# A change to a kernel

A Trainium2 kernel in raw Bass. Each change is traced through the code before it is run; then its result is given, and at the end why.

## The inputs

From the reference program:

~~~python
D_MODEL = 1024
BATCH = 1
SEQ = 256
DEPTH = 2
N_A_LAYERS = DEPTH // 2
N_B_LAYERS = DEPTH - N_A_LAYERS
N_DENSE_LAYERS = (DEPTH + 1) // 2
N_MOE_LAYERS = DEPTH // 2
HGRN_EXPAND = 128
HGRN_HEADS = D_MODEL // HGRN_EXPAND
HGRN_DK = HGRN_EXPAND
HGRN_DV = D_MODEL // HGRN_HEADS
HGRN_CHUNK = 64
SWA_HEAD_DIM = 64
SWA_Q_HEADS = D_MODEL // SWA_HEAD_DIM
SWA_KV_HEADS = 4
SWA_GROUP = SWA_Q_HEADS // SWA_KV_HEADS
WINDOW = 128
REL_BUCKETS = 32
REL_MAX_DIST = 128
D_FF_DENSE = 2816
N_EXPERTS = 8
TOP_K = 2
D_FF_EXPERT = 3584
MOE_BLOCK = 256
NORM_EPS = 1e-6
kernel_name = 'hybrid_hgrn2_swa_yoco_moe'
_drawn_inputs = setup_inputs
def setup_inputs(seed: int = 0) -> dict:
    key = jax.random.key(seed)
    ks = jax.random.split(key, 24)
    D = D_MODEL
    f32 = jnp.float32
    def w(k, shape, fan_in):
        return jax.random.normal(k, shape, f32) * (fan_in ** -0.5)
    def gain(k, shape):
        return 1.0 + 0.05 * jax.random.normal(k, shape, f32)
    q_width = SWA_Q_HEADS * SWA_HEAD_DIM
    kv_width = 2 * SWA_KV_HEADS * SWA_HEAD_DIM
    return {
        'x': jax.random.normal(ks[0], (BATCH, SEQ, D), f32),
        'hgrn_w_in': w(ks[1], (N_A_LAYERS, D, 4 * D), D),
        'hgrn_lb': 0.1 * jax.random.normal(ks[2], (DEPTH + 1, D), f32),
        'hgrn_gnorm': gain(ks[3], (N_A_LAYERS, HGRN_DV)),
        'hgrn_w_out': w(ks[4], (N_A_LAYERS, D, D), D),
        'swa_w_q': w(ks[5], (N_B_LAYERS, D, q_width), D),
        'swa_q_gain': gain(ks[6], (N_B_LAYERS, SWA_HEAD_DIM)),
        'swa_sink': jax.random.normal(ks[7], (N_B_LAYERS, SWA_Q_HEADS), f32),
        'swa_w_o': w(ks[8], (N_B_LAYERS, q_width, D), q_width),
        'kv_norm': gain(ks[9], (D,)),
        'kv_w': w(ks[10], (D, kv_width), D),
        'k_gain': gain(ks[11], (SWA_HEAD_DIM,)),
        'rel_bias': 0.5 * jax.random.normal(ks[12], (REL_BUCKETS, SWA_Q_HEADS), f32),
        'attn_norm': gain(ks[13], (DEPTH, D)),
        'ffn_norm': gain(ks[14], (DEPTH, D)),
        'ffn_w_gate': w(ks[15], (N_DENSE_LAYERS, D, D_FF_DENSE), D),
        'ffn_w_up': w(ks[16], (N_DENSE_LAYERS, D, D_FF_DENSE), D),
        'ffn_w_down': w(ks[17], (N_DENSE_LAYERS, D_FF_DENSE, D), D_FF_DENSE),
        'moe_router': w(ks[18], (N_MOE_LAYERS, D, N_EXPERTS), D),
        'moe_w_gate': w(ks[19], (N_MOE_LAYERS, N_EXPERTS, D, D_FF_EXPERT), D),
        'moe_w_up': w(ks[20], (N_MOE_LAYERS, N_EXPERTS, D, D_FF_EXPERT), D),
        'moe_w_down': w(ks[21], (N_MOE_LAYERS, N_EXPERTS, D_FF_EXPERT, D), D_FF_EXPERT),
    }
def setup_inputs(seed=0):
    import zlib
    import numpy as np
    out = dict(_drawn_inputs(seed))
    spreads = {}
    factors = {}
    for name, (base, spread) in spreads.items():
        noise = np.random.default_rng([zlib.crc32(name.encode()), seed]).standard_normal(out[name].shape)
        drawn = base * np.exp(spread * noise) if base else spread * noise
        out[name] = jnp.asarray(drawn.astype(out[name].dtype))
    for name, factor in factors.items():
        out[name] = (out[name] * factor).astype(out[name].dtype)
    return out
~~~

## The kernel

This version passes the check below. Parts that the changes do not touch are left out, as marked.

~~~python
import math
from contextlib import ExitStack
import numpy as np
import concourse.bass as bass
from concourse import mybir
P = 128
D = 1024
KT = D // P
T = 256
TT = T // P
HEADS, HD = 8, 128
CH = 64
NCH = T // CH
QH, KVH, AD = 16, 4, 64
# ... lines 15 to 17 left out
FF = 2816
# ... lines 19 to 26 left out
N_IN, N_OUT, N_FF, N_DOWN, N_K, N_Q, N_V, N_O = 16, 4, 2 * FF // 256, FF // 256, 1, 4, 1, 4
C_OUT = N_IN
C_FF = C_OUT + N_OUT
C_DOWN = C_FF + N_FF
C_KV = C_DOWN + N_DOWN
# ... lines 32 to 34 left out
C_MOE = C_O + N_O
CAP, GRPS, GTOK = 96, 3, 32
SUPERS = ((0, 512), (2048, 384))
# ... lines 38 to 67 left out
def build_program(nc, a, out):
# ... lines 69 to 71 left out
    MUL, ADD, SUB = ALU.mult, ALU.add, ALU.subtract
    def plain(ap):
        return ap.bitcast(f32)
# ... lines 75 to 78 left out
    for part in (1, 0, 2, 3):
# ... lines 80 to 85 left out
    for half in range(2):
# ... lines 87 to 90 left out
    def up_source(e, i):
        sup, half, kt = i // (2 * KT), i // KT % 2, i % KT
        at, n = SUPERS[sup]
# ... lines 94 to 102 left out
    with ctx:
# ... lines 104 to 111 left out
        ht_hi = sb(ctx, "ht_hi", [P, KT, T], f32r)
        ht_lo = sb(ctx, "ht_lo", [P, KT, T], f32r)
# ... lines 114 to 131 left out
        ssq = sb(ctx, "ssq", [P, 32])
        rstd = sb(ctx, "rstd", [P, 32])
# ... lines 134 to 145 left out
        qT = sb(s, "qT", [P, HEADS, T])
        gT = sb(s, "gT", [P, HEADS, T])
        eT = sb(s, "eT", [P, HEADS, T])
        q_from = [sb(s, f"q_from{j}", [P, HEADS, NCH - 1 - j, CH]) for j in range(NCH - 1)]
        val = sb(s, "val", [P, TT, D])
        og = sb(s, "og", [P, TT, D])
# ... lines 152 to 218 left out
        which = sb(ctx, "which", [P, E + 1])
# ... lines 220 to 226 left out
        banks = [ctx.enter_context(nc.psum_tensor(f"bank{i}", [P, 512], f32)) for i in range(8)]
        turn = banks[6:8]
# ... lines 229 to 239 left out
        dve_own = sem("dve_own")
        pool_own = sem("pool_own")
        turned = sem("turned")
        turn_hi = sem("turn_hi")
        turn_free = sem("turn_free")
        eps_ready = sem("eps_ready")
        rstd_ready = sem("rstd_ready")
        root_ready = sem("root_ready")
# ... lines 248 to 250 left out
        proj_free = sem("proj_free")
# ... lines 252 to 283 left out
        y_ready = sem("y_ready")
        o_done = sem("o_done")
        sq_ready = sem("sq_ready")
        ssq_ready = sem("ssq_ready")
# ... lines 288 to 337 left out
        block = ctx.enter_context(nc.Block())
        def proj_bank(c):
            return banks[c % 4] if c < 12 else banks[4 + c % 2]
        def split_view(buf, c, width):
            return buf[:, c % SPLIT, :].rearrange("p (k c) -> p k c", c=width)
        def up_slot(i):
# ... lines 344 to 349 stand in the diff
        FRESH_1 = [banks[4], banks[5], banks[2], banks[3]]
        FRESH_2 = {(0, 0): banks[6], (0, 1): banks[7], (1, 0): banks[4], (1, 1): banks[5]}
        LO_FFN, LO_KV, LO_Q = 4, 8, 12
        END_BANKS = [banks[1], banks[2], banks[5], banks[0]]
        TURN0 = TURN_ATT
        H_MOE = 8
# ... lines 356 to 365 left out
        def _(sp):
            for t in range(TT):
                sp.dma_start(h[:, t, :], a["x"][0][P * t:P * t + P, :]).then_inc(x_loaded[t], 16)
            loads = [
                (const[:, K_HOT:K_END], a["shape_constants"][:, K_HOT:K_END]),
                (rel[:, :], a["rel_bias"]),
                (gain_row[:, :], a["ffn_norm"][1:2, :].to_broadcast([P, D])),
                (gnorm[:, :], a["hgrn_gnorm"][0:1, :].to_broadcast([P, HD])),
# ... lines 374 to 377 left out
            for c, src in enumerate(stream):
# ... lines 379 to 381 left out
                if c == C_FF + 4:
# ... lines 383 to 440 left out
        def _(pool):
# ... lines 442 to 456 left out
            pool.wait_ge(proj_free, N_IN - 8)
            for t in range(TT):
                g = og[:, t, :].rearrange("p (h e) -> p h e", e=HD)
                nc.gpsimd.tensor_tensor(g, g, gnorm[:, :].unsqueeze(1).to_broadcast([P, HEADS, HD]), MUL).then_inc(og_ready, 1)
            inverse_root(2)
            inverse_root(3)
            for t in range(TT):
# ... lines 464 to 472 left out
                then(nc.gpsimd.tensor_scalar(mine, tok_sum[:, 3, t:t + 1], 1.0 / D, EPS, MUL, ADD))
# ... lines 474 to 491 left out
            for t in range(TT):
                for i in range(2):
                    at = bass.IndirectOffsetOnAxis(ap=early_slot[:, t, i:i + 1], axis=0)
                    nc.gpsimd.indirect_dma_start(out=early[:, t, i, :], out_offset=None, in_=slot_rows, in_offset=at).then_inc(fetched[t][i], 16)
# ... lines 496 to 504 left out
        def _(act):
            own = [0]
            nxt = [0]
            ta = [0]
# ... lines 509 to 512 left out
            def round_chunk(c, slot_raw, raw_count, slot):
# ... lines 514 to 516 left out
                nc.scalar.activation(w_hi[:, slot, :], raw[:, slot_raw, :], ACT.Copy).then_inc(hi_ready, 1)
            def round_to(c_last):
                while nxt[0] <= c_last:
                    c = nxt[0]
                    round_chunk(c, c % RAW, 16 * (c // RAW + 1), c % SPLIT)
                    nxt[0] += 1
            def head_roots(at, n, width, count):
                act.wait_ge(ssq_ready, count)
                nc.scalar.activation(rstd[:, at:at + n], ssq[:, at:at + n], ACT.Sqrt, bias=eps[:, :], scale=1.0 / width).then_inc(root_ready, 1)
            def norm_stats(i, tiles=range(TT)):
                for t in tiles:
                    if i:
                        act.wait_ge(h_part, 4 * (i - 1) + 2 * t + 2)
                    spare = hidT[0][:, 0:2, :, :].rearrange("p g m t -> p (g m t)") if i == 3 else xs[:, t, :]
                    nc.scalar.activation(spare, h[:, t, :], ACT.Square, accum_out=tok_sum[:, i, t:t + 1]).then_inc(stats_ready, 1)
            def fresh_round(hi, gain_at, turned_at, group):
                t, half = group
                act.wait_ge(fresh_turned, turned_at + 2 * t + half + 1)
                for k in range(4):
                    kt = 4 * half + k
# ... lines 537 to 549 stand in the diff
                             (vecs[16:24, :], a["kv_norm"].rearrange("(r c) -> r c", c=P)),
                             (vecs[24:48, :], a["hgrn_lb"].rearrange("l (r c) -> (l r) c", c=P))):
                act.dma_start(dst, src).then_inc(vecs_loaded, 16)
            act.dma_start(const[:, P:K_HOT], a["shape_constants"][:, P:K_HOT]).then_inc(consts_loaded, 16)
            act.wait_ge(eps_ready, 1)
            nc.scalar.activation(warm[:, :], eps[:, :], ACT.Square)
            act.wait_ge(x_loaded[0], 16)
            norm_stats(0, [0])
            def round_x(pairs):
                for u in pairs:
                    act.wait_ge(fresh_turned, u + 1)
                    for k in range(2):
                        kt = 2 * u + k
                        ins = nc.scalar.activation(ht_hi[:, kt, :], FRESH_1[u][:, T * k:T * k + T], ACT.Copy,
                                                   scale=cols[:, kt:kt + 1])
                    ins.then_inc(fresh_hi, 1)
            half_chunk = lambda buf, part: buf[:, 0, 1024 * part:1024 * part + 1024]
            act.wait_ge(turn_free, 1)
            round_x((0, 1))
            act.wait_ge(first_full, 16)
            nc.scalar.activation(half_chunk(w_hi, 0), half_chunk(raw, 0), ACT.Copy).then_inc(first_hi, 1)
            round_x((2, 3))
            act.wait_ge(raw_full[0], 16)
            nc.scalar.activation(half_chunk(w_hi, 1), half_chunk(raw, 1), ACT.Copy).then_inc(hi_ready, 1)
            nxt[0] = 1
            round_to(LEAD - 1)
# ... lines 576 to 579 left out
            ta[0] += 3
            flatT = lambda buf: buf[:, :, :].rearrange("p h t -> p (h t)")
            for c in range(N_IN):
                round_to(c + LEAD)
# ... lines 584 to 590 left out
                bank = proj_bank(c)
                part, i = divmod(c, 4)
                if part == 0:
# ... lines 594 to 596 left out
                elif part >= 2:
                    dst = val if part == 2 else og
                    for t in range(TT):
                        ins = nc.scalar.activation(dst[:, t, 256 * i:256 * i + 256], bank[:, 256 * t:256 * t + 256],
                                                   ACT.Copy if part == 2 else ACT.Silu, scale=tok_rstd[:, 0, t:t + 1])
                    ins.then_inc(proj_free, 1)
                if c == 4:
                    act.wait_ge(f_ready, HEADS)
                    nc.scalar.activation(flatT(gT), flatT(fT), ACT.Ln).then_inc(ln_ready, 1)
                if c == 8:
                    act.wait_ge(rel_ready, 1)
                    nc.scalar.activation(flatT(eT), flatT(gT), ACT.Exp).then_inc(exp_ready, 1)
                if c == 10:
                    act.wait_ge(q_scaled, 1)
                    nc.scalar.activation(flatT(eT), flatT(gT), ACT.Exp, scale=-1.0).then_inc(expk_ready, 1)
                    act.wait_ge(decays, 1)
                    nc.scalar.activation(dec[:, :, :], dec[:, :, :], ACT.Exp).then_inc(dec_ready, 1)
            blocks = ROWS // P
# ... lines 615 to 629 stand in the diff
                fresh_round(ht_hi, 16, 4, group)
            norm_stats(1, [1])
            round_to(C_FF + 1)
            for b in range(FF // 256):
                g = C_FF + 2 * b
                round_to(g + LEAD)
                act.wait_ge(gate_scaled, b + 1)
                nc.scalar.activation(ff_silu[:, b % 2, :], ff_silu[:, b % 2, :], ACT.Silu).then_inc(silu_ready, 1)
                round_to(g + 1 + LEAD)
                act.wait_ge(hid_ready, b + 1)
                nc.scalar.activation(mid_hi[:, 2 * b:2 * b + 2, :], ff_hid[:, b % 2, :].rearrange("p (k t) -> p k t", k=2),
                                     ACT.Copy).then_inc(mid_rounded, 1)
            round_to(C_KV)
# ... lines 643 to 645 left out
            round_to(C_Q)
            for j, group in enumerate(GROUPS):
                act.wait_ge(fresh_lo, LO_KV + j + 1)
                fresh_round(ht_hi, 8, 8, group)
# ... lines 650 to 654 left out
            round_to(C_Q + 1)
            act.wait_ge(chunk_used, C_KV + 1)
            act.wait_ge(rstd_ready, 3)
            for t in range(TT):
                mine = tok_rstd[:, 2, t:t + 1]
                keys = banks[0][:, 256 * t:256 * t + 256]
                nc.scalar.activation(kk[:, t, :], keys, ACT.Copy, scale=mine).then_inc(kv_out, 1)
                nc.scalar.activation(ksq[:, t, :], keys, ACT.Square, scale=mine).then_inc(kv_out, 1)
            round_to(C_Q + 2)
            head_roots(0, TT * KVH, AD, 4 + 1)
            ta[0] += TT
            def query_roots(half):
                for t in range(TT):
# ... lines 668 to 671 left out
                    nc.scalar.activation(xs[:, t, 512 * half:512 * half + 512], banks[2 + 2 * half + t][:, :],
                                         ACT.Square, scale=tok_rstd[:, 2, t:t + 1]).then_inc(sq_ready, 1)
                head_roots(QH * half, QH, AD, 4 + 1 + TT * (half + 1))
            round_to(C_Q + 3)
            query_roots(0)
            round_to(C_O)
            query_roots(1)
            round_to(C_O + 1)
            ta[0] += 4
            def att_round(g):
                use = ta[0] + 4 * g + 3
                act.wait_ge(turned, use + 1)
                nc.scalar.activation(ht_hi[:, 2 * g:2 * g + 2, :],
                                     turn[use % 2][:, :].rearrange("p (k t) -> p k t", k=2), ACT.Copy).then_inc(turn_hi, 1)
            for g in range(KVH):
# ... lines 687 to 699 left out
                if g == 0:
                    act.wait_ge(chunk_used, C_V + 1)
                    for t in range(TT):
                        nc.scalar.activation(vt[:, t, :], banks[1][:, 256 * t:256 * t + 256], ACT.Copy,
                                             scale=tok_rstd[:, 2, t:t + 1]).then_inc(kv_out, 1)
            att_round(KVH - 2)
            round_to(C_O + 3)
            att_round(KVH - 1)
            ta[0] += 4 * KVH
            assert ta[0] == TURN_ATT
            round_to(C_MOE - 1)
            def rows_copy(group):
                t, half = group
                act.wait_ge(raw_turned, 2 * t + half + 1)
                nc.scalar.activation(hnT[:, 4 * half:4 * half + 4, P * t:P * t + P],
                                     RAW_TURN[group][:, :].rearrange("p (k t) -> p k t", k=4), ACT.Copy).then_inc(rows_turned_act, 1)
# ... lines 716 to 722 left out
            nc.scalar.activation(xs[:, 1, :], xs[:, 1, :], ACT.Copy, scale=tok_rstd[:, 3, 1:2]).then_inc(hn_ready[1], 1)
# ... lines 724 to 726 left out
            assert ta[0] == TURN0 and nxt[0] == C_MOE
            act.wait_ge(routed, 1)
            n_items = act.value_load(items[0:1, 16:17], min_val=E, max_val=MAX_ITEMS)
            with act.Fori(0, n_items) as n:
                for sup, (_, w) in enumerate(SUPERS):
                    act.wait_ge(up_used, n * N_UP + (2 * sup + 1) * KT)
# ... lines 733 to 737 left out
                nc.scalar.activation(yb[:, 0:512], banks[6][0:CAP, :], ACT.Copy)
                nc.scalar.activation(yb[0:GTOK, 768:1024], banks[6][CAP:P, 0:256], ACT.Copy)
                nc.scalar.activation(yb[GTOK:2 * GTOK, 768:1024], banks[6][CAP:P, 256:512], ACT.Copy).then_inc(yb_ready, 1)
# ... lines 741 to 746 left out
        def _(dve):
            own = [0]
            nxt = [0]
            td = [0]
# ... lines 751 to 754 left out
            def rest_chunk(c, slot_raw, slot):
                dve.wait_ge(hi_ready, c + 1)
                nc.vector.tensor_tensor(w_lo[:, slot, :], raw[:, slot_raw, :], plain(w_hi[:, slot, :]), SUB).then_inc(split_ready, 1)
# ... lines 758 to 762 left out
            def fresh_rest(hi, lo, gain_at, lo_at, group):
                t, half = group
                dve.wait_ge(fresh_hi, lo_at + 2 * t + half + 1)
                for k in range(4):
                    kt = 4 * half + k
                    ins = nc.vector.scalar_tensor_tensor(
                        out=lo[:, kt, P * t:P * t + P], in0=FRESH_2[group][:, P * k:P * k + P],
                        scalar=cols[:, gain_at + kt:gain_at + kt + 1], in1=plain(hi[:, kt, P * t:P * t + P]), op0=MUL, op1=SUB)
                ins.then_inc(fresh_lo, 1)
# ... lines 772 to 785 stand in the diff
                if len(dst.shape) == 3:
                    src = src.rearrange("p (a b) -> p a b", a=dst.shape[1])
                nc.vector.tensor_copy(dst, src).then_inc(turn_free, 1)
                td[0] += 1
            def add_part(c, done, group, bank, scale):
                t, half = group
                if group == (1, 1):
                    dve.wait_ge(chunk_used, c + 1)
                else:
                    dve.wait_ge(part_done, done + 2 * t + half + 1)
                part = h[:, t, 512 * half:512 * half + 512]
                if scale is None:
                    nc.vector.tensor_tensor(part, part, bank[:, :], ADD).then_inc(h_part, 1)
                else:
                    nc.vector.scalar_tensor_tensor(out=part, in0=bank[:, :], scalar=scale, in1=part, op0=MUL, op1=ADD).then_inc(h_part, 1)
            rounded = [0]
            nc.vector.memset(eT[:, 0, 0:P], 0.0).then_inc(blank_ready, 1)
            nc.vector.memset(eps[:, :], EPS).then_inc(eps_ready, 1)
            turn_copy(cols[:, 0:16], 16)
            dve.wait_ge(turn_free, 1)
            def rest_x(pairs):
                for u in pairs:
                    dve.wait_ge(fresh_hi, u + 1)
                    for k in range(2):
                        kt = 2 * u + k
                        ins = nc.vector.scalar_tensor_tensor(
                            out=ht_lo[:, kt, :], in0=FRESH_1[u][:, T * k:T * k + T], scalar=cols[:, kt:kt + 1],
                            in1=plain(ht_hi[:, kt, :]), op0=MUL, op1=SUB)
                    ins.then_inc(fresh_lo, 1)
            half_chunk = lambda buf, part: buf[:, 0, 1024 * part:1024 * part + 1024]
            rest_x((0, 1))
            dve.wait_ge(first_hi, 1)
            nc.vector.tensor_tensor(half_chunk(w_lo, 0), half_chunk(raw, 0), plain(half_chunk(w_hi, 0)), SUB).then_inc(first_lo, 1)
            rest_x((2, 3))
            dve.wait_ge(hi_ready, 1)
            nc.vector.tensor_tensor(half_chunk(w_lo, 1), half_chunk(raw, 1), plain(half_chunk(w_hi, 1)), SUB).then_inc(split_ready, 1)
# ... lines 822 to 824 left out
            dve.wait_ge(turn_free, 2)
# ... lines 826 to 828 left out
            nc.vector.tensor_tensor(lb[:, 0:3, :], cols[:, 40:64].rearrange("p (l k) -> p l k", l=3),
                                    lb[:, 3:4, :].to_broadcast([P, 3, 8]), SUB).then_inc(lb_logit, 1)
# ... lines 831 to 838 left out
            def mask_scores(hd):
                dve.wait_ge(turned, td[0] + 1)
                if hd >= 2:
                    dve.wait_ge(o_done, hd - 1)
                nc.vector.tensor_tensor(sc[:, hd % 2, :], turn[td[0] % 2][:, 0:3 * P], const[:, K_TRI:K_TRI + 3 * P],
                                        MUL).then_inc(turn_free, 1)
                td[0] += 1
            flatT = lambda buf: buf[:, :, :].rearrange("p h t -> p (h t)")
            def scale_features(c):
                dst = fT if c < 4 else qT
# ... lines 849 to 852 left out
            for c in range(N_IN):
# ... lines 854 to 859 left out
                if c == 2:
                    dve.wait_ge(turned, td[0] + 1)
                    nc.vector.tensor_tensor(bias_row[:, :], turn[td[0] % 2][0:QH, 0:3 * P], const[0:QH, K_MASK:K_MASK + 3 * P],
# ... lines 863 to 865 left out
                    nc.vector.tensor_tensor(kgain[:, :], kgain[:, :], qgain[:, :], MUL).then_inc(turn_free, 1)
                    td[0] += 1
                if c < 4:
                    dve.wait_ge(f_sigmoid, c + 1)
                    for hd in (2 * c, 2 * c + 1):
                        nc.vector.tensor_scalar(fT[:, hd, :], fT[:, hd, :], lb[:, 7, hd:hd + 1], lb[:, 6, hd:hd + 1],
                                                MUL, ADD).then_inc(f_ready, 1)
                if c == 5:
                    dve.wait_ge(ln_ready, 1)
                    dve.wait_ge(keep_ready, 1)
                    for part in (slice(0, 1024), slice(1024, 2048)):
                        if part.start:
                            rest_to(c + LEAD + 1)
                        scanned = nc.vector.tensor_tensor_scan(flatT(eT)[:, part], xs[:, :, :].rearrange("p t d -> p (t d)")[:, part],
                                                               flatT(gT)[:, part], 0.0, MUL, ADD)
# ... lines 881 to 883 left out
                if c == 6:
                    then(nc.vector.tensor_copy(mid[:, :, :], chunks(eT)[:, :, :, CH // 2 - 1]))
                    then(nc.vector.tensor_copy(tot[:, :, :], chunks(eT)[:, :, :, CH - 1]))
                    nc.vector.tensor_tensor(chunks(gT), chunks(eT), mid[:, :, :].unsqueeze(3).to_broadcast([P, HEADS, NCH, CH]),
                                            SUB).then_inc(rel_ready, 1)
                if c == 7:
# ... lines 890 to 895 left out
                    for j in range(NCH - 1):
                        for i in range(j + 1, NCH):
                            ins = nc.vector.tensor_tensor(dec[:, k, :], mid[:, :, i], mid[:, :, j], SUB)
                            k += 1
                    ins.then_inc(decays, 1)
                if c == 10:
                    then(nc.vector.tensor_scalar(flatT(fT), flatT(fT), -1.0, 1.0, MUL, ADD))
                if c == 9:
                    dve.wait_ge(exp_ready, 1)
                    dve.wait_ge(feat_free, 8)
                    nc.vector.tensor_tensor(flatT(qT), flatT(qT), flatT(eT), MUL).then_inc(q_scaled, 1)
                if c == 11:
                    dve.wait_ge(expk_ready, 1)
                    nc.vector.tensor_tensor(flatT(fT), flatT(fT), flatT(eT), MUL)
                    dve.wait_ge(dec_ready, 1)
                    dve.wait_ge(q_scaled, 1)
                if c in (11, 12, 13):
                    j = c - 11
                    k = sum(NCH - 1 - jj for jj in range(j))
                    for i in range(j + 1, NCH):
                        ins = nc.vector.tensor_tensor(q_from[j][:, :, i - j - 1, :], chunks(qT)[:, :, i, :],
                                                      dec[:, k + i - j - 1, :].unsqueeze(2).to_broadcast([P, HEADS, CH]), MUL)
                    if c == 13:
                        ins.then_inc(hgrn_ready, 1)
# ... lines 920 to 957 stand in the diff
            add(1, 0)
            rest(0, 0)
            add(1, 1)
            rest(0, 1)
            rest(1, 0)
            rest(1, 1)
            rest_to(C_FF + 1)
            for b in range(FF // 256):
                g = C_FF + 2 * b
                rest_to(g + LEAD)
                if b == 4:
                    dve.wait_ge(router_loaded, 16)
                    nc.vector.tensor_tensor(router[:, :, :], router[:, :, :], cols[:, 24:32].unsqueeze(2).to_broadcast([P, KT, E]),
# ... lines 971 to 981 left out
                if b >= 1:
                    dve.wait_ge(mid_rounded, b)
                    nc.vector.tensor_tensor(mid_lo[:, 2 * b - 2:2 * b, :], ff_hid[:, (b - 1) % 2, :].rearrange("p (k t) -> p k t", k=2),
                                            plain(mid_hi[:, 2 * b - 2:2 * b, :]), SUB).then_inc(mid_split, 1)
# ... lines 986 to 991 left out
            nc.vector.tensor_tensor(mid_lo[:, 2 * b - 2:2 * b, :], ff_hid[:, (b - 1) % 2, :].rearrange("p (k t) -> p k t", k=2),
                                    plain(mid_hi[:, 2 * b - 2:2 * b, :]), SUB).then_inc(mid_split, 1)
            rest_to(C_KV)
            down_to = [[banks[4], banks[5]], [banks[2], banks[3]]]
            add = lambda t, half: add_part(C_KV - 1, 3, (t, half), down_to[t][half], tok_rstd[:, 1, t:t + 1])
            rest = lambda t, half: fresh_rest(kv_hi, kv_lo, 32, LO_KV, (t, half))
            add(0, 0)
            add(0, 1)
            add(1, 0)
            rest(0, 0)
            add(1, 1)
            rest(0, 1)
            rest(1, 0)
            rest(1, 1)
            rest_to(C_Q)
            for group in GROUPS:
                fresh_rest(ht_hi, ht_lo, 8, LO_Q, group)
            rest_to(C_Q + 1)
            dve.wait_ge(kv_out, 2 * TT)
# ... lines 1011 to 1017 stand in the diff
                nc.vector.tensor_tensor(k2[:, :, :, i, :].rearrange("p t g e -> p (t g) e"), heads(kflat),
                                        kgain[:, :].unsqueeze(1).to_broadcast([P, TT * KVH, AD]), MUL).then_inc(keys_ready, 1)
            rest_to(C_Q + 3)
            def query_sums(half):
                for t in range(TT):
                    dve.wait_ge(sq_ready, 4 + TT * half + t + 1)
                    at = QH * half + 8 * t
                    nc.vector.tensor_reduce(ssq[:, at:at + 8], heads(xs[:, t, 512 * half:512 * half + 512]), AX.X, ADD).then_inc(ssq_ready, 1)
            def query_norms(half):
                dve.wait_ge(root_ready, 4 + half)
                both = rstd[:, QH * half:QH * half + QH]
                then(nc.vector.reciprocal(both, both))
                for t in range(TT):
                    at = QH * half + 8 * t
                    part = rstd[:, at:at + 8]
                    then(nc.vector.tensor_scalar(part, part, tok_rstd[:, 2, t:t + 1], None, MUL))
                    nc.vector.tensor_tensor(heads(xs[:, t, 512 * half:512 * half + 512]), heads(banks[2 + 2 * half + t][:, :]),
                                            part.unsqueeze(2).to_broadcast([P, 8, AD]), MUL).then_inc(q_normed, 1)
            query_sums(0)
            query_norms(0)
# ... lines 1038 to 1044 left out
            def largest(g):
# ... lines 1046 to 1053 left out
                nc.vector.tensor_tensor(sinkd[:, g, :, :], snk, mx[:, g, :, :], SUB)
# ... lines 1055 to 1064 left out
            def att_rest(g):
                dve.wait_ge(turn_hi, rounded[0] + 1)
                nc.vector.tensor_tensor(ht_lo[:, 2 * g:2 * g + 2, :], turn[td[0] % 2][:, :].rearrange("p (k t) -> p k t", k=2),
                                        plain(ht_hi[:, 2 * g:2 * g + 2, :]), SUB).then_inc(turn_free, 1)
                rounded[0] += 1
                td[0] += 1
# ... lines 1071 to 1089 left out
            add = lambda t, half: add_part(C_MOE - 1, 6, (t, half), OUT_BANKS[t][half], None)
            add(0, 0)
            add(0, 1)
# ... lines 1093 to 1185 left out
            with dve.Fori(0, n_items) as n:
                for sup, (_, w) in enumerate(SUPERS):
                    dve.wait_ge(up_used, n * N_UP + (2 * sup + 2) * KT)
# ... lines 1189 to 1205 left out
            for t in range(TT):
                for half in range(2):
                    part = h[:, t, 512 * half:512 * half + 512]
                    dve.wait_ge(end_full, 2 * t + half + 1)
                    nc.vector.tensor_tensor(part, part, END_BANKS[2 * t + half][:, :], ADD).then_inc(combined, 1)
        @block.tensor
        def _(pe):
# ... lines 1213 to 1218 left out
            def turn_bank():
                if tp[0] >= 2:
                    pe.wait_ge(turn_free, tp[0] - 1)
                bank = turn[tp[0] % 2]
                tp[0] += 1
                return bank
            def turn_rows(rows, quarters=range(4)):
                for u in quarters:
                    bank = turn_bank()
                    for k in range(2):
                        for t in range(TT):
                            kt = 2 * u + k
                            ins = nc.tensor.transpose(bank[:, 256 * k + P * t:256 * k + P * t + P],
                                                      rows(t)[:, P * kt:P * kt + P], ident)
                    ins.then_inc(turned, 1)
            def turn_fresh(t, half, at):
                pe.wait_ge(h_part, at + 2 * t + half + 1)
                bank = FRESH_2[(t, half)]
# ... lines 1237 to 1246 left out
            def split_since(since, kt):
                if since is not None and kt % 2 == 0:
                    pe.wait_ge(turn_free, since + kt // 2 + 1)
# ... lines 1250 to 1260 left out
            def to_rows(c, width, kts, k0, n_k, hi, lo, dst, since=None, tell=False, fresh=None, then_turn=None):
                pe.wait_ge(split_ready, c + 1)
                wh, wl = split_view(w_hi, c, width), split_view(w_lo, c, width)
                for t in range(TT):
                    for q in range(max(1, width // 512)):
                        w = min(width, 512)
                        for k in range(kts):
                            kt = k0 + k
                            if t == q == 0:
                                split_since(since, kt)
                            if fresh is not None and q == 0 and (t, k) in fresh:
                                pe.wait_ge(fresh_lo, fresh[t, k])
                            tok = slice(P * t, P * t + P)
                            cut = slice(w * q, w * q + w)
                            ins = product(dst(t, q), (hi[:, kt, tok], lo[:, kt, tok]), (wh[:, k, cut], wl[:, k, cut]),
                                          kt == 0, kt == n_k - 1)
                        if k0 + kts == n_k and tell == "parts" and (t, q) != (1, 1):
                            ins.then_inc(part_done, 1)
                        if then_turn is not None and (t, q) == (1, 0):
                            turn_fresh(0, 0, then_turn)
                            turn_fresh(0, 1, then_turn)
                    if t == 0 and tell == "tile" and k0 + kts == n_k:
                        ins.then_inc(tile_done, 1)
                ins.then_inc(chunk_used, 1)
                if then_turn is not None:
                    turn_fresh(1, 0, then_turn)
                    turn_fresh(1, 1, then_turn)
            pe.wait_ge(blank_ready, 1)
            for _ in range(10):
                nc.tensor.matmul(banks[0][:, 0:P], eT[:, 0, 0:P], eT[:, 0, 0:P], start=True, stop=True)
            pe.wait_ge(ident_loaded, 16)
            pe.wait_ge(gain_loaded, 16)
            nc.tensor.transpose(turn_bank()[:, 0:16], bias_row[:, 0:P], const[0:16, K_ID:K_ID + 16]).then_inc(turned, 1)
            for t in range(TT):
                pe.wait_ge(x_loaded[t], 16)
                for kt in range(KT):
# ... lines 1297 to 1301 left out
            nc.tensor.transpose(turn_bank()[:, 0:48], vecs[:, :], const[0:48, K_ID:K_ID + 48]).then_inc(turned, 1)
            for _ in range(11):
                nc.tensor.matmul(banks[0][:, 0:P], eT[:, 0, 0:P], eT[:, 0, 0:P], start=True, stop=True)
            def first_features(bank):
                wh, wl = split_view(w_hi, 0, 256), split_view(w_lo, 0, 256)
                for part in range(2):
                    if part:
# ... lines 1309 to 1311 left out
                    for half in range(2):
                        cut, dst = slice(P * half, P * half + P), bank[:, 256 * half:256 * half + 256]
                        for k in range(4 * part, 4 * part + 4):
                            if half == 0 and k % 2 == 0:
                                pe.wait_ge(fresh_lo, k // 2 + 1)
                            nc.tensor.matmul(dst, wh[:, k, cut], ht_hi[:, k, :], start=k == half == 0, stop=False, skip_group_check=True)
                            nc.tensor.matmul(dst, wh[:, k, cut], ht_lo[:, k, :], start=False, stop=False, skip_group_check=True)
                            ins = nc.tensor.matmul(dst, wl[:, k, cut], ht_hi[:, k, :], start=False, stop=k == KT - 1, skip_group_check=True)
                ins.then_inc(chunk_used, 1)
            def project(c):
# ... lines 1322 to 1325 left out
                if c >= 14:
                    pe.wait_ge(proj_free, c - 9)
                bank = proj_bank(c)
                if c == 0:
                    first_features(bank)
                elif c < 8:
                    to_features(c, bank, ht_hi, ht_lo)
                else:
                    to_rows(c, 256, KT, 0, KT, ht_hi, ht_lo, lambda t, q: bank[:, 256 * t:256 * t + 256])
            for c in range(14):
                project(c)
                if c == 1:
# ... lines 1338 to 1340 left out
                    nc.tensor.matmul(turn_bank()[0:QH, 0:3 * P], rel[:, :], const[0:BUCKETS, K_HOT:K_HOT + 3 * P],
                                     start=True, stop=True).then_inc(turned, 1)
            pe.wait_ge(hgrn_ready, 1)
            def scores(hd):
                bank = turn_bank()
                score_use.append(tp[0])
                key = lambda j: fT[:, hd, CH * j:CH * j + CH]
                whole = lambda bank_rows, at, w, st, mv: nc.tensor.matmul(bank[bank_rows:bank_rows + CH, at:at + w], st, mv, start=True, stop=True)
                later = lambda j, i, n: q_from[j][:, hd, i - j - 1:i - j - 1 + n, :].rearrange("p i s -> p (i s)")
                whole(0, 0, CH, key(0), qT[:, hd, 0:CH])
                whole(0, CH, CH, key(0), later(0, 1, 1))
                whole(0, 2 * P, P, key(0), later(0, 2, 2))
                whole(CH, 0, P, key(1), qT[:, hd, 0:P])
                whole(CH, 2 * P, P, key(1), later(1, 2, 2))
                whole(0, P, CH, key(2), qT[:, hd, P:P + CH])
                whole(0, P + CH, CH, key(2), later(2, 3, 1))
# ... lines 1357 to 1365 stand in the diff
                nc.tensor.matmul(d1, s_[:, 2 * P:3 * P], v0, start=True, stop=False)
                nc.tensor.matmul(d1, s_[:, P:2 * P], v1, start=False, stop=True).then_inc(o_done, 1)
            score_use = []
            scores(0)
            scores(1)
            project(14)
            readout(0)
            scores(2)
# ... lines 1374 to 1390 stand in the diff
                for i in range(2):
                    to_features(C_FF + 2 * b + i, banks[2 * (b % 2) + i], ht_hi, ht_lo,
                                {0: LO_FFN + 3, 4: LO_FFN + 4} if b + i == 0 else None)
                    if b + i == 0:
                        spread_row(1)
            down_bank = [[banks[4], banks[5]], [banks[2], banks[3]]]
            for i in range(N_DOWN):
                pe.wait_ge(mid_split, i + 1)
                to_rows(C_DOWN + i, D, 2, 2 * i, FF // P, mid_hi, mid_lo, lambda t, q: down_bank[t][q][:, :], None, "parts",
# ... lines 1400 to 1406 left out
            two_tiles = lambda bank: lambda t, q: bank[:, 256 * t:256 * t + 256]
            def queries(i):
                half, part = divmod(i, 2)
                to_rows(C_Q + i, 512, 4, 4 * part, KT, ht_hi, ht_lo, lambda t, q: banks[2 + 2 * half + t][:, :], None, "tile",
                        fresh={(t, 0): LO_Q + 2 * t + part + 1 for t in range(TT)} if half == 0 else None)
            queries_turned = []
            def turn_queries(half):
                for t in range(TT):
                    pe.wait_ge(q_normed, TT * half + t + 1)
                    bank = turn_bank()
                    for k in range(4):
                        ins = nc.tensor.transpose(bank[:, P * k:P * k + P], xs[:, t, P * (4 * half + k):P * (4 * half + k) + P], ident)
                    ins.then_inc(turned, 1)
                queries_turned.append(tp[0])
            to_rows(C_KV, 256, KT, 0, KT, kv_hi, kv_lo, two_tiles(banks[0]),
# ... lines 1422 to 1425 left out
            for t in range(TT):
                bank = turn_bank()
                for g in range(KVH):
                    ins = nc.tensor.transpose(bank[:, P * g:P * g + P], k2[:, t, g, :, :].rearrange("p i e -> p (i e)"), ident)
                ins.then_inc(turned, 1)
            turn_queries(0)
            queries(N_Q - 1)
            def logits(g):
# ... lines 1434 to 1439 left out
                if g % 2 == 0:
                    pe.wait_ge(turn_free, queries_turned[g // 2])
                def one_head(t, hh, told, by):
                    head, seen = GRP * g + hh, P * (t + 1)
                    rows = slice(AD * (hh % 2), AD * (hh % 2) + AD)
                    bank, at = (0, P * hh) if t == 0 else (1 + hh % 2, 2 * P * (hh // 2))
                    ins = nc.tensor.matmul(LOGIT_BANKS[g % 2][bank][:, at:at + seen], aqT[rows, head // 2, P * t:P * t + P],
# ... lines 1447 to 1458 left out
            def turn_probs(g):
                for u in range(3):
                    bank = turn_bank()
# ... lines 1462 to 1464 left out
                    ins.then_inc(turned, 1)
                return tp[0]
            def attend(g, turned_by):
                pT = pTs[g % 2]
                pe.wait_ge(turn_free, turned_by)
                bank = turn_bank()
                for hh in range(GRP):
                    row, at = AD * (hh % 2), 256 * (hh // 2)
# ... lines 1473 to 1477 left out
                ins.then_inc(turned, 1)
# ... lines 1479 to 1484 left out
            def project_out(i):
                pe.wait_ge(turn_free, attended[i])
# ... lines 1487 to 1499 left out
            def finish_out(t, q):
                tok, cut = slice(P * t, P * t + P), slice(512 * q, 512 * q + 512)
                for i in (2, 3):
                    if t == q == 0:
                        pe.wait_ge(turn_free, attended[i])
# ... lines 1505 to 1631 left out
~~~

## The check

Each version is built for the chip and then run in the instruction-level simulator with its race detector on. The run must end, and the outputs must be finite and agree with the reference within bounds. A version can fail by a data race, a semaphore race, a deadlock, NaN or inf, wrong values, a read of memory that it has not written, or a refusal by the build. The simulator fills memory that was never written with NaN and refuses most reads of bytes that still belong to an earlier tile.

## Change 1, to the kernel above

~~~diff
--- before.py
+++ after.py
@@ -344,6 +344,8 @@
             k = i % UP_RING
             return raw[:, (C_MOE + k) % RAW, :] if k < RAW else up_more[:, k - RAW, :]
         LOGIT_BANKS = ([banks[2], banks[3], banks[0]], [banks[4], banks[5], banks[1]])
+        PAIR_BANKS = [banks[0], banks[1], banks[4], banks[5]]
+        HGRN_OUT = [[banks[2], banks[3]], [banks[0], banks[1]]]
         OUT_BANKS = [[banks[2], banks[3]], [banks[0], banks[4]]]
         TURN_ATT = 3 + HEADS + 4 + TT + 4 + 4 * KVH
         GROUPS = ((0, 0), (0, 1), (1, 0), (1, 1))
@@ -537,13 +539,12 @@
                     ins = nc.scalar.activation(hi[:, kt, P * t:P * t + P], FRESH_2[group][:, P * k:P * k + P], ACT.Copy,
                                                scale=cols[:, gain_at + kt:gain_at + kt + 1])
                 ins.then_inc(fresh_hi, 1)
-            def turn_split(hi):
-                for u in range(4):
-                    act.wait_ge(turned, ta[0] + 1)
-                    bank = turn[ta[0] % 2]
-                    nc.scalar.activation(hi[:, 2 * u:2 * u + 2, :], bank[:, :].rearrange("p (k t) -> p k t", k=2),
-                                         ACT.Copy).then_inc(turn_hi, 1)
-                    ta[0] += 1
+            def turn_split(hi, u):
+                act.wait_ge(turned, ta[0] + 1)
+                bank = turn[ta[0] % 2]
+                nc.scalar.activation(hi[:, 2 * u:2 * u + 2, :], bank[:, :].rearrange("p (k t) -> p k t", k=2),
+                                     ACT.Copy).then_inc(turn_hi, 1)
+                ta[0] += 1
             act.dma_start(bias_row[:, 0:P], a["attn_norm"].rearrange("l (r c) -> (l r) c", c=P)).then_inc(gain_loaded, 16)
             act.dma_start(const[:, 0:P], a["shape_constants"][:, 0:P]).then_inc(ident_loaded, 16)
             for dst, src in ((vecs[0:16, :], a["ffn_norm"].rearrange("l (r c) -> (l r) c", c=P)),
@@ -615,15 +616,24 @@
             act.dma_start(slot_rows.rearrange("(n p) d -> p n d", p=P),
                           a["shape_constants"][:, K_ZERO:K_ZERO + D].unsqueeze(1).to_broadcast([P, blocks, D])).then_inc(rows_zeroed, 16)
             nc.scalar.activation(warm[:, :], eps[:, :], ACT.Sqrt)
-            for i in range(2):
-                act.wait_ge(o_done, 4 * i + 4)
-                for t in range(TT):
-                    b = 2 * t + i
-                    nc.scalar.activation(eT[:, 2 * b:2 * b + 2, :].rearrange("p h t -> p (h t)"), banks[b][:, :],
-                                         ACT.Square).then_inc(sq_ready, 1)
-                head_roots(4 * TT * i, 4 * TT, HD, TT * (i + 1))
+            def pair_squares(u):
+                act.wait_ge(o_done, 2 * u + 2)
+                nc.scalar.activation(eT[:, 2 * u:2 * u + 2, :].rearrange("p h t -> p (h t)"), PAIR_BANKS[u][:, :],
+                                     ACT.Square).then_inc(sq_ready, 1)
             ta[0] += HEADS
-            turn_split(ht_hi)
+            pair_squares(0)
+            pair_squares(1)
+            head_roots(0, 4, HD, 1)
+            head_roots(4, 4, HD, 2)
+            round_to(C_OUT + 2)
+            pair_squares(2)
+            head_roots(8, 4, HD, 3)
+            turn_split(ht_hi, 0)
+            turn_split(ht_hi, 1)
+            pair_squares(3)
+            head_roots(12, 4, HD, 4)
+            turn_split(ht_hi, 2)
+            turn_split(ht_hi, 3)
             round_to(C_FF)
             norm_stats(1, [0])
             for group in GROUPS:
@@ -772,14 +782,13 @@
             def copy_row(i):
                 dve.wait_ge(row_full, i + 1)
                 nc.vector.tensor_copy(rstd_row[:, :], banks[5][:, 0:T]).then_inc(row_ready, 1)
-            def turn_rest(hi, lo):
-                for u in range(4):
-                    dve.wait_ge(turn_hi, rounded[0] + 1)
-                    bank = turn[td[0] % 2]
-                    nc.vector.tensor_tensor(lo[:, 2 * u:2 * u + 2, :], bank[:, :].rearrange("p (k t) -> p k t", k=2),
-                                            plain(hi[:, 2 * u:2 * u + 2, :]), SUB).then_inc(turn_free, 1)
-                    td[0] += 1
-                    rounded[0] += 1
+            def turn_rest(hi, lo, u):
+                dve.wait_ge(turn_hi, rounded[0] + 1)
+                bank = turn[td[0] % 2]
+                nc.vector.tensor_tensor(lo[:, 2 * u:2 * u + 2, :], bank[:, :].rearrange("p (k t) -> p k t", k=2),
+                                        plain(hi[:, 2 * u:2 * u + 2, :]), SUB).then_inc(turn_free, 1)
+                td[0] += 1
+                rounded[0] += 1
             def turn_copy(dst, part=None):
                 dve.wait_ge(turned, td[0] + 1)
                 src = turn[td[0] % 2][:, :] if part is None else turn[td[0] % 2][:, 0:part]
@@ -920,38 +929,43 @@
                 if c >= 14:
                     mask_scores(2 * (c - 14))
                     mask_scores(2 * (c - 14) + 1)
-            def head_sums(n):
-                b = 2 * (n % 2) + n // 2
-                dve.wait_ge(sq_ready, n + 1)
-                nc.vector.tensor_reduce(ssq[:, 4 * n:4 * n + 4],
-                                        eT[:, 2 * b:2 * b + 2, :].rearrange("p h t -> p (h t)").rearrange("p (n e) -> p n e", e=HD),
+            def pair_sums(u):
+                dve.wait_ge(sq_ready, u + 1)
+                nc.vector.tensor_reduce(ssq[:, 4 * u:4 * u + 4],
+                                        eT[:, 2 * u:2 * u + 2, :].rearrange("p h t -> p (h t)").rearrange("p (n e) -> p n e", e=HD),
                                         AX.X, ADD).then_inc(ssq_ready, 1)
-            for hd in range(4, HEADS):
-                mask_scores(hd)
-                if hd in (5, 6):
-                    head_sums(hd - 5)
-            y = flatT(qT)
-            for i in range(2):
-                dve.wait_ge(root_ready, i + 1)
-                part = rstd[:, 4 * TT * i:4 * TT * i + 4 * TT]
+            y = flatT(gT)
+            def pair_rows(u):
+                dve.wait_ge(root_ready, u + 1)
+                part = rstd[:, 4 * u:4 * u + 4]
                 then(nc.vector.reciprocal(part, part))
-                if i == 0:
+                if u == 0:
                     dve.wait_ge(og_ready, TT)
-                    dve.wait_ge(o_done, HEADS)
-                for hd in range(4 * i, 4 * i + 4):
+                for hd in (2 * u, 2 * u + 1):
                     for t in range(TT):
-                        at = 4 * TT * i + 4 * t + hd % 4
+                        n = 2 * t + hd % 2
                         ins = nc.vector.scalar_tensor_tensor(
-                            out=y[:, D * t + HD * hd:D * t + HD * hd + HD], in0=banks[2 * t + i][:, HD * (hd % 4):HD * (hd % 4) + HD],
-                            scalar=rstd[:, at:at + 1], in1=og[:, t, HD * hd:HD * hd + HD], op0=MUL, op1=MUL)
-                    if hd % 2:
-                        ins.then_inc(y_ready, 1)
-                    if hd == 1:
-                        head_sums(2)
-                        head_sums(3)
-            turn_rest(ht_hi, ht_lo)
+                            out=y[:, D * t + HD * hd:D * t + HD * hd + HD], in0=PAIR_BANKS[u][:, HD * n:HD * n + HD],
+                            scalar=rstd[:, 4 * u + n:4 * u + n + 1], in1=og[:, t, HD * hd:HD * hd + HD], op0=MUL, op1=MUL)
+                ins.then_inc(y_ready, 1)
+            mask_scores(4)
+            pair_sums(0)
+            mask_scores(5)
+            pair_sums(1)
+            mask_scores(6)
+            pair_rows(0)
+            mask_scores(7)
+            pair_rows(1)
+            pair_sums(2)
+            turn_rest(ht_hi, ht_lo, 0)
+            pair_rows(2)
+            turn_rest(ht_hi, ht_lo, 1)
+            pair_sums(3)
+            pair_rows(3)
+            turn_rest(ht_hi, ht_lo, 2)
+            turn_rest(ht_hi, ht_lo, 3)
             rest_to(C_FF)
-            add = lambda t, half: add_part(C_FF - 1, 0, (t, half), banks[2 * t + half], None)
+            add = lambda t, half: add_part(C_FF - 1, 0, (t, half), HGRN_OUT[t][half], None)
             rest = lambda t, half: fresh_rest(ht_hi, ht_lo, 16, LO_FFN, (t, half))
             add(0, 0)
             add(0, 1)
@@ -1011,7 +1025,7 @@
             heads = lambda ap: ap.rearrange("p (n e) -> p n e", e=AD)
             kflat = kk[:, :, :].rearrange("p t c -> p (t c)")
             nc.vector.tensor_reduce(ssq[:, 0:TT * KVH], heads(ksq[:, :, :].rearrange("p t c -> p (t c)")), AX.X, ADD).then_inc(ssq_ready, 1)
-            dve.wait_ge(root_ready, 3)
+            dve.wait_ge(root_ready, 5)
             then(nc.vector.reciprocal(rstd[:, 0:TT * KVH], rstd[:, 0:TT * KVH]))
             then(nc.vector.tensor_tensor(heads(kflat), heads(kflat), rstd[:, 0:TT * KVH].unsqueeze(2).to_broadcast([P, TT * KVH, AD]), MUL))
             for i in range(2):
@@ -1357,9 +1371,9 @@
                 whole(CH, P, P, key(3), qT[:, hd, P:T]).then_inc(turned, 1)
             def readout(hd):
                 pe.wait_ge(turn_free, score_use[hd])
-                at = HD * (hd % 4)
-                d0 = banks[hd // 4][:, at:at + HD]
-                d1 = banks[2 + hd // 4][:, at:at + HD]
+                at = HD * (hd % 2)
+                d0 = PAIR_BANKS[hd // 2][:, at:at + HD]
+                d1 = PAIR_BANKS[hd // 2][:, 2 * HD + at:2 * HD + at + HD]
                 s_ = sc[:, hd % 2, :]
                 v0, v1 = (val[:, t, HD * hd:HD * hd + HD] for t in range(2))
                 nc.tensor.matmul(d0, s_[:, 0:P], v0, start=True, stop=True)
@@ -1374,17 +1388,28 @@
             readout(1)
             scores(3)
             project(15)
-            for hd in range(2, HEADS):
+            for hd in range(2, HEADS - 2):
+                if hd == 4:
+                    pe.wait_ge(proj_free, 7)
                 readout(hd)
-                if hd + 2 < HEADS:
-                    scores(hd + 2)
+                scores(hd + 2)
             since = tp[0]
-            for u in range(4):
+            def turn_pair(u):
                 pe.wait_ge(y_ready, u + 1)
-                turn_rows(lambda t: qT[:, :, :].rearrange("p h t -> p (h t)")[:, D * t:D * t + D], [u])
-            for i in range(N_OUT):
-                to_rows(C_OUT + i, D, 2, 2 * i, KT, ht_hi, ht_lo, lambda t, q: banks[2 * t + q][:, :], since, "parts",
+                turn_rows(lambda t: gT[:, :, :].rearrange("p h t -> p (h t)")[:, D * t:D * t + D], [u])
+            def project_hgrn(i):
+                to_rows(C_OUT + i, D, 2, 2 * i, KT, ht_hi, ht_lo, lambda t, q: HGRN_OUT[t][q][:, :], since, "parts",
                         then_turn=0 if i == N_OUT - 1 else None)
+            pe.wait_ge(proj_free, 8)
+            readout(6)
+            turn_pair(0)
+            readout(7)
+            turn_pair(1)
+            project_hgrn(0)
+            turn_pair(2)
+            turn_pair(3)
+            for i in range(1, N_OUT):
+                project_hgrn(i)
             for b in range(FF // 256):
                 if b >= 2:
                     pe.wait_ge(hid_ready, b - 1)
~~~

### Trace

1. The diff, hunk by hunk.
 - Bank tables: adds `PAIR_BANKS` = banks 0, 1, 4, 5 and `HGRN_OUT` = [[2, 3], [0, 1]].
 - `turn_split(hi, u)`: one quarter per call; touches `turned`, `turn_hi`, banks 6/7.
 - ACT tail of the first layer: four `pair_squares(u)` and four `head_roots` of width 4, with `round_to(C_OUT + 2)` and the turn splits interleaved; touches `eT`, `rstd`, `sq_ready`, `root_ready`.
 - `turn_rest(hi, lo, u)`: one quarter per call; touches `turn_free`.
 - DVE tail: `pair_sums`, `pair_rows`, `y` moved from `qT` to `gT`, wait on `o_done` dropped, `add` reads `HGRN_OUT`.
 - Key norms: wait on `root_ready` changes from 3 to 5.
 - `readout`: both token tiles of a head pair go to one bank.
 - PE tail: waits on `proj_free` 7 and 8, `turn_pair`, `project_hgrn` interleaved.

2. Banks of `readout`. `proj_bank` puts c=8..11 in banks 0..3, c=12 and 14 in bank 4, c=13 and 15 in bank 5. `project(14)` waits `proj_free` >= 5, so c=8..12 are drained before `readout(0)` writes bank 0. Heads 2, 3 use bank 1 (c=9, drained). Head 4 uses bank 4 after `pe.wait_ge(proj_free, 7)`, which is c=14. Head 6 uses bank 5 after `proj_free` 8, which is c=15. Closed.

3. Does `start=True` in a shared bank hurt? Head 0 writes columns 0:128 (d0, start and stop), then d1 at 256:384 as start followed by one accumulation. Head 1 uses 128:256 and 384:512. The Trainium skill's PSUM page says the start flag clears the bits of the bank, not its data. No group is open while another starts, since the three matmuls of a readout are consecutive on PE. Closed.

4. Indices. Column block n of a pair bank is 2t + hd%2. `pair_sums(u)` reduces the 512 squares in `eT[:, 2u:2u+2, :]` to `ssq[:, 4u:4u+4]`, `head_roots(4u, 4, HD, u+1)` covers the same columns, and `pair_rows` reads `rstd[:, 4u+n]` with n = 2t + hd%2. They agree for u=0 and u=3 (columns 12..15).

5. `o_done` no longer waited by DVE. `pair_rows(u)` waits `root_ready` u+1. ACT incremented that after `pair_squares(u)`, which waited `o_done` 2u+2. The order from PE reaches DVE through ACT, and the square of that bank has also ended because `ssq_ready` followed `sq_ready`. Closed.

6. `gT` as `y`. It holds 8*256 = 2048 = TT*D elements. Its last printed ACT reader is the `Exp` with scale -1.0, announced by `expk_ready`, which DVE waits at c=11. `qT` is still read by `scores(7)` when `pair_rows(0)` may run, so the move is needed. Buffers that may share this space later are in lines left out.

7. Deadlock walk. DVE: mask 4, sums 0, mask 5, sums 1, mask 6, rows 0, mask 7, rows 1, sums 2, rest 0, rows 2, rest 1, sums 3, rows 3, rest 2, rest 3. Sums 0 and 1 need squares 0 and 1 (`o_done` 2 and 4): `readout(3)` needs only mask 3. Mask 6 needs `scores(6)`, issued after `readout(4)`, which needs mask 4. Rows 0 needs root 1 and `og_ready`; the pool's product waits `proj_free` 8, independent of the later DVE work printed.
 Mask 7 needs `scores(7)` and `o_done` 6, both reached with mask 5. Sums 2 needs `o_done` 6. Rest 0 needs `turn_split(ht_hi, 0)`, after root 3, which sums 2 supplied. Sums 3 needs `o_done` 8: `readout(7)` needs mask 7 and comes before `turn_pair(1)`. The chain moves.

8. `round_to(C_OUT + 2)` rounds chunk 18 before the turn splits. Could it wait for chunk 16, whose use needs those splits? That depends on `SPLIT` and the waits of `round_chunk`, which are left out. Nothing printed shows a cycle.

9. Turn banks. `since = tp[0]` follows `scores(7)`, so quarter u is freed at `turn_free` since+u+1, in the order of the DVE calls. `project_hgrn(0)` with kt 0, 1 waits only since+1. Its destinations are banks 2, 3 (drained projections) and 0, 1, whose last readers are `pair_rows(0)` and `(1)`; `turn_pair(1)` waited `y_ready` 2. Closed.
 The transposes interleaved between chunks write banks 6/7, not the open groups.
 `turn_fresh(1, 0)` and `(1, 1)` wait `h_part` 3 and 4, so every `HGRN_OUT` bank is read before the FFN reuses banks 0 to 3. Banks 4 and 5 were read before `y_ready` 3 and 4. Closed.

10. Counters crossing into the second layer. `sq_ready`: old 2*2 = 4, new 4; the later wait `4 + TT * half + t + 1` stands. `ssq_ready`: old 4, new 4; `head_roots(0, TT * KVH, AD, 4 + 1)` stands.
 `root_ready`: each `head_roots` gives one. Old: 2 in the first layer, key roots third, query roots fourth and fifth. New: 4 in the first layer, key roots fifth, query roots sixth and seventh. The diff raises the key wait to 5.

11. Does the query wait follow? `query_norms` reads `dve.wait_ge(root_ready, 4 + half)`, and no hunk touches it. For half 0 it asks for 4; for half 1 it asks for 5. Both are already met once DVE has passed the key wait of 5. The needed values are now 6 and 7.

12. Is there another order between the query root and its reader? ACT in `query_roots(0)` ends with `head_roots(0, QH, AD, 4 + 1 + TT)`, waiting `ssq_ready` 7, then writes `rstd[:, 0:16]` by `Sqrt`. DVE gives the seventh `ssq_ready` as the last instruction of `query_sums(0)`, then passes the empty wait and issues `then(nc.vector.reciprocal(both, both))` on `rstd[:, 0:16]`. The edge runs only from DVE's sums to ACT's root; nothing runs back from the root to the reciprocal. `query_sums(0)` waits `sq_ready`, which precedes that root on ACT and does not cover it. So an ACT write and a DVE read and write of the same 16 columns are unordered.
 The columns hold key and first-layer values, so this first meeting is not a read of unwritten memory.
 Half 1 repeats the fault on `rstd[:, 16:32]`.

13. Weighing. The first-layer rearrangement holds on the printed lines, with chunk 18's rounding unseen. The stale `root_ready` threshold is certain on every schedule and leaves `rstd[:, 0:16]` raced between ACT's `Sqrt` and DVE's `reciprocal`. Wrong query norms would follow, but the race detector should report the unordered pair first. The forecast is a data race in the query norms of the second layer.

Verdict before the run: it fails with a data race (chance of passing: 3 in 100).

### Result

The version failed with a data race.

~~~text
RaceCondition: Single-core race (core 0)
WRITE(rstd) without proper synchronization with prior op WRITE(rstd) which is DVE instruction #259, but this WRITE is only synchronized with DVE instructions through #258.
Prior Instruction I-1901 : DVE Reciprocal wait:S[root_ready]>=4 out=[dt.float32@rstd_set:[[32, 128], [1, 16]]] in=[dt.float32@rstd_set:[[32, 128], [1, 16]]]  update:S[dve_own]++1
Current Instruction I-1265 : ACT Activation wait:S[ssq_ready]>=7 out=[dt.float32@rstd_set:[[32, 128], [1, 16]]] in=[dt.float32@ssq_set:[[32, 128], [1, 16]], dt.float32@eps_set:[[1, 128], [1, 1]], 0.015625, 0] func=ActivationFunctionType.Sqrt  update:S[root_ready]++1
~~~

## Trying a fix

Steps 11 and 12 found this fault. The message's DVE `Reciprocal` still waits `root_ready` >= 4, and the ACT `Sqrt` it collides with, waiting `ssq_ready` >= 7, is the sixth increment of `root_ready`. The query waits have to become 6 and 7, so `4 + half` needs `6 + half`.

~~~diff
--- before.py
+++ after.py
@@ -1039,5 +1039,5 @@
                     nc.vector.tensor_reduce(ssq[:, at:at + 8], heads(xs[:, t, 512 * half:512 * half + 512]), AX.X, ADD).then_inc(ssq_ready, 1)
             def query_norms(half):
-                dve.wait_ge(root_ready, 4 + half)
+                dve.wait_ge(root_ready, 6 + half)
                 both = rstd[:, QH * half:QH * half + QH]
                 then(nc.vector.reciprocal(both, both))
~~~

Four first-layer roots, one key root and two query roots make 7 increments, so waits of 6 and 7 name exactly the root that each reciprocal reads. Both are supplied by ACT after `query_sums` of the same half, so no cycle arises. The remaining risk is a second fault hidden behind this one: a left-out wait on `root_ready` or `y_ready`, chunk 18's early rounding, or a buffer that shares space with `gT`. Chance of passing: 85 in 100.

The patched version passed the check.

The run confirms the patch, though not on a chip. It cures the fault: each reciprocal waits for the increment of the root whose columns it reads, which adds no order beyond that dependence and takes back nothing of the change. The same line covers `rstd[:, 16:32]`, which the message did not name. The left-out lines named as a risk gave no failure under this check, and no hunk was tested alone.

## Why change 1 failed

Where one engine makes all the increments of a semaphore in its own order, as ACT does in the printed lines with `root_ready`, a wait for at least a count orders its reader after a given increment only when the threshold is no lower than that increment's place in the count. In the kernel before the change, `4 + half` was that place, since the query roots were the fourth and fifth.

A chip would be harmed: as the Trainium skill's overview states, the engines synchronize only through semaphores, so the reciprocal can take stale columns and the root can overwrite its result. Not run on a chip.

The trace in hindsight. The forecast was right, by the right cause; steps 10, 11 and 12 decide it, and they hold.

Two clauses are false, and the verdict rests on neither. Step 5 opens by saying that DVE no longer waits on `o_done`. Only the wait for `HEADS` is dropped: `mask_scores` still waits `o_done` for `hd >= 2`, as step 7 uses for mask 7. Step 6 says that `scores(7)` makes the move of `y` from `qT` to `gT` needed. `scores(7)` reads of `qT` only `qT[:, 7, :]`, columns 1792 to 2047 of the flat buffer, while `pair_rows(0)` writes columns 0 to 255 and 1024 to 1279, which are heads 0 and 4, and their scores were masked before it. `pair_rows(1)` comes after mask 7, so that overlap does not show the move to be needed.

Step 8 left the rounding of chunk 18 open, because `SPLIT` and the waits of `round_chunk` are in lines left out; step 6 left buffers sharing `gT`'s space open likewise. The patched version keeps those lines and differs from the failing one in the query wait alone, so neither doubt led to a failure under the check.

To carry over. When a change alters how many increments a shared counting semaphore receives, recount every later absolute threshold on that semaphore, those outside the diff included; one raised threshold does not show that the rest were raised.
